# A change to a kernel

A Trainium2 kernel in raw Bass. Each change is traced through the code before it is run; then its result is given, and at the end why.

## The inputs

From the reference program:

~~~python
D_MODEL = 1024
BATCH = 1
SEQ = 512
DEPTH = 2
HEAD_DIM = 64
A_Q_HEADS = 8
A_KV_HEADS = 2
WINDOW = 128
ROPE_DIM = HEAD_DIM // 4
ROPE_THETA = 500000.0
B_HEADS = 4
B_DK = 64
B_DV = 64
C_HEADS = 4
C_DK = 64
C_DV = 64
CONV_WIDTH = 4
CHUNK = 64
D_FF = -(-8 * D_MODEL // (3 * 256)) * 256
D_MIX = A_Q_HEADS * HEAD_DIM + B_HEADS * B_DV + C_HEADS * C_DV
C_CONV_CH = C_HEADS * (2 * C_DK + C_DV)
IN_SIZES = (A_Q_HEADS * HEAD_DIM, A_KV_HEADS * HEAD_DIM, A_KV_HEADS * HEAD_DIM,
            B_HEADS * B_DK, B_HEADS * B_DK, B_HEADS * B_DV, B_HEADS * B_DV,
            C_CONV_CH, C_HEADS * C_DV, C_HEADS, C_HEADS)
D_IN = sum(IN_SIZES)
NORM_EPS = 1e-6
SSD_EXPAND = 2
SSD_INNER = SSD_EXPAND * D_MODEL
SSD_HEAD_DIM = 64
SSD_HEADS = SSD_INNER // SSD_HEAD_DIM
SSD_GROUPS = 4
SSD_STATE = 128
SSD_CONV = 5
SSD_CHUNK = 128
SSD_CONV_CH = SSD_INNER + 2 * SSD_GROUPS * SSD_STATE
DIFF_HEAD_DIM = 64
DIFF_HEADS = D_MODEL // (2 * DIFF_HEAD_DIM)
Q_BLOCK = 128
def setup_inputs(seed=0):
    out = dict(first_inputs(seed))
    for name, value in second_inputs(seed + 1).items():
        if name != "x":
            out[name + "_2"] = value
    return out
def setup_inputs(seed=0):
    import zlib
    import numpy as np
    out = dict(_drawn_inputs(seed))
    spreads = {}
    factors = {'attn_q_norm': 8.0,
     'attn_k_norm': 8.0,
     'attn_sinks': 8.0,
     'hgrn_out_norm': 6.538,
     'gdn_out_norm': 8.0,
     'norm_ffn': 2.742,
     'mem_2': 6.445,
     'conv_b_2': 64.0,
     'd_skip_2': 200.0,
     'ssd_norm_w_2': 200.0,
     'diff_lam_2': 8.0,
     'diff_norm_w_2': 64.0,
     'w_mem_kv_2': 6.172,
     'w_br_cross_2': 6.148,
     'gate_b_2': 8.0,
     'ln_g_2': 3.986,
     'ln_b_2': 3.894}
    for name, (base, spread) in spreads.items():
        noise = np.random.default_rng([zlib.crc32(name.encode()), seed]).standard_normal(out[name].shape)
        drawn = base * np.exp(spread * noise) if base else spread * noise
        out[name] = __import__('jax').numpy.asarray(drawn.astype(out[name].dtype))
    for name, factor in factors.items():
        out[name] = (out[name] * factor).astype(out[name].dtype)
    return out
~~~

## The kernel

This version passes the check below. Parts that the changes do not touch are left out, as marked.

~~~python
import math
from contextlib import ExitStack
import concourse.bass as bass
from concourse import mybir
F32 = mybir.dt.float32
F32R = mybir.dt.float32r
I32 = mybir.dt.int32
ALU = mybir.AluOpType
ACT = mybir.ActivationFunctionType
AX = mybir.AxisListType.X
D = 1024
S = 512
FF = 2816
ALPHA = 4.0 ** 0.25
TWO_PI = 2.0 * math.pi
RING = 3
NSP = 4
KS = 2
# ... lines 19 to 21 left out
EARLY = 16
# ... lines 23 to 56 left out
class Engine:
# ... lines 58 to 60 left out
    def wait_ge(self, *marks):
        for mark in marks:
            if mark is not None and self.known.get(mark[0], 0) < mark[1]:
                self.e.wait_ge(mark[0].handle, mark[1])
                self.known[mark[0]] = mark[1]
    def now(self):
        return (self.done, self.done.n) if self.done.n else None
    def own(self):
# ... lines 69 to 86 left out
class Vector(Engine):
    def tt(self, o, a, b, op, par=False):
        if not par:
            self.own()
        self.e.tensor_tensor(o, a, b, op).then_inc(*self.done.up())
        return self.now()
    def ts(self, o, a, s1, s2, op0, op1=None, par=False):
        if not par:
            self.own()
        if op1 is None:
# ... lines 97 to 100 left out
    def stt(self, o, a, s1, b, op0, op1, par=False):
        if not par:
            self.own()
        self.e.scalar_tensor_tensor(out=o, in0=a, scalar=s1, in1=b, op0=op0, op1=op1).then_inc(*self.done.up())
        return self.now()
    def red(self, o, a, op, par=False):
        if not par:
            self.own()
        self.e.tensor_reduce(o, a, AX, op).then_inc(*self.done.up())
        return self.now()
    def rec(self, o, a, par=False):
        if not par:
            self.own()
        self.e.reciprocal(o, a).then_inc(*self.done.up())
        return self.now()
    def cp(self, o, a, par=False):
        if not par:
            self.own()
        self.e.tensor_copy(o, a).then_inc(*self.done.up())
        return self.now()
    def zero(self, o):
        self.own()
# ... lines 123 to 126 left out
    def scan(self, o, a, b, par=False):
        if not par:
            self.own()
# ... lines 130 to 134 left out
    def bn_stats(self, o, a):
        self.own()
        self.e.bn_stats(o, a).then_inc(*self.done.up())
        return self.now()
    def bn_aggr(self, o, a):
        self.own()
        self.e.bn_aggr(o, a).then_inc(*self.done.up())
        return self.now()
class Scalar(Engine):
    def act(self, o, a, f, scale=1.0, bias=None, acc=None, par=False):
        if not par:
            self.own()
        kw = dict(scale=scale)
        if bias is not None:
            kw["bias"] = bias
        if acc is not None:
# ... lines 151 to 154 left out
        return self.act(o, a, ACT.Copy, par=par)
class Dma(Engine):
    def move(self, sem, out, in_):
        if sem.n:
            self.wait_ge((sem, sem.n))
        self.e.dma_start(out, in_).then_inc(*sem.up(16))
        return (sem, sem.n)
# ... lines 162 to 171 left out
class Block:
    def __init__(self, key, w, n0, nw, kt, x, ev, nt=4, by_token=True, ns=512, ready=(), before=None, after=None,
                 fence=False, ks=KS, m0=0, pool="gemm", cost_ev=(0.7, 0)):
        self.key, self.w, self.n0, self.nw, self.kt, self.x, self.ev = key, w, n0, nw, kt, x, ev
        self.nt, self.by_token, self.ns, self.ready = nt, by_token, ns, ready
        self.before, self.after, self.fence = before or {}, after or {}, fence
        self.cost = 1 if isinstance(x, tuple) else 2
        self.ks, self.m0, self.pool, self.cost_ev = ks, m0, pool, cost_ev
        self.pairs = by_token and nw == 256 and pool == "main"
        self.chunks = [("gemm", self, k0) for k0 in range(0, kt, ks)]
    def tile(self, m):
        return ((self.key, m // 2 * 2), m % 2 * 256) if self.pairs else ((self.key, m), 0)
class Ada:
    def __init__(self, l, nb, scr, last=None):
        self.key, self.l, self.nb, self.scr, self.fence, self.cost = ("ada", l, nb), l, nb, scr, False, 0
        self.ks, self.nw = KS, 512
        self.last = last
        self.chunks = [("ada", self, k0) for k0 in range(0, 8, KS)]
# ... lines 190 to 217 left out
def program(nc, T, out):
    ctx = ExitStack()
    with ctx:
# ... lines 221 to 229 left out
        with nc.sbuf_tensor("HTh", [128, 8, S], F32R) as hh, nc.sbuf_tensor("HTl", [128, 8, S], F32R) as hl:
            HT = (hh, hl)
        HF = sb("HF", [128, 2, 4096])
        SPL = [(sb(f"sph{i}", [128, KS, 512], F32R), sb(f"spl{i}", [128, KS, 512], F32R)) for i in range(NSP)]
        RG = [sb(f"ring{i}", [128, KS, 512]) for i in range(RING)]
# ... lines 235 to 248 left out
        Zd = nc.dram_tensor("zd", (4, 128, 2048), F32, kind="Internal").ap()
        Gd = nc.dram_tensor("gd", (4, 128, 3072), F32, kind="Internal").ap()
        Dg = nc.dram_tensor("dgd", (4, 128, 1024), F32, kind="Internal").ap()
        Cg = nc.dram_tensor("cgd", (4, 128, 1024), F32, kind="Internal").ap()
        GTd = nc.dram_tensor("gtd", (2, 2048), F32, kind="Internal").ap()
        KVd = nc.dram_tensor("kvd", (2, 128, 4096), F32, kind="Internal").ap()
        Xd = nc.dram_tensor("xd", (128, 4, 1024), F32, kind="Internal").ap()
        banks = [ctx.enter_context(nc.psum_tensor(f"ps{i}", [128, 512], F32)) for i in range(8)]
        pe_done, dve_done, act_done, pool_done, sp_done = [sem(n) for n in (
            "pe_done", "dve_done", "act_done", "pool_done", "sp_done")]
        ld = {n: sem(f"ld_{n}") for n in ("cst", "pos", "x", "c", "c1", "nf", "xsave", "xback", "r1", "gtb", "gtrow", "gtrow2",
                                          "mem", "kv", "c2", "r2", "gateb", "z0", "z1", "dg", "cg", "lng", "lnb")}
        ring_in = [sem(f"ring_in{i}") for i in range(RING)]
        early_in = [sem(f"early_in{i}") for i in range(EARLY)]
# ... lines 263 to 266 left out
        at = Marks()
        bank_of, plans, past = {}, {}, set()
        POOLS = dict(gemm=(0, 1, 2, 3), side=(4, 5, 6, 7), main=(0, 1), gdn=(2, 3), att=(4, 5), hgrn=(6, 7), xm=(2,), wout=(0, 1, 6, 7),
# ... lines 270 to 283 left out
        def ar(off, *shape, of=None):
            n = 1
            for s in shape:
                n *= s
            assert off + n <= ARENA, (off, n)
            v = (AR if of is None else of)[:, off:off + n]
            if len(shape) == 2:
                v = v.rearrange("p (a b) -> p a b", a=shape[0])
            elif len(shape) == 3:
                v = v.rearrange("p (a b c) -> p a b c", a=shape[0], b=shape[1])
            return v
# ... lines 295 to 301 left out
        def weave(q, phase, main, sides, gates=(), chain=(), turn=1 << 30):
            gens = {name: gen for name, gen, _, _ in sides}
            gens["main"] = main
            if phase in plans:
                for name in plans[phase]:
                    next(gens[name], None)
                for name, gen in gens.items():
                    assert next(gen, "end") == "end", (phase, name, q.name)
                return
            plan, over, count, load = [], set(), {}, dict(dve=q.t, act=q.t)
            due, slot, gates = {}, 0, dict(gates)
            def step(name):
                plan.append(name)
                said = next(gens[name], "end")
                if said == "end":
                    over.add(name)
                    return
                count[name] = count.get(name, 0) + 1
                d, a = (said or (0, 0))[:2]
                load["dve"] = max(load["dve"], q.t) + d
                load["act"] = max(load["act"], q.t) + a
                due[name] = max(load["dve"] if d else q.t, load["act"] if a else q.t) + 0.3
            def met(cond):
                if isinstance(cond, tuple):
                    return cond[0] in over or count.get(cond[0], 0) >= cond[1]
                return slot >= cond
            def can():
                out = []
                for n, _, after, first in sides:
                    if n not in over and all(x in over for x in after):
                        c = first.get(count.get(n, 0), 0) if isinstance(first, dict) else first
                        if all(met(x) for x in (c if isinstance(c, list) else [c])):
                            out.append((due.get(n, 0), n))
                return out
            def pick(ready):
                return min(ready, default=(0, None))[1]
            def go_on():
                ready = can()
                who = pick(ready)
                q.t = max(q.t, dict((n, d) for d, n in ready)[who])
                step(who)
            def soon(names, when):
                return pick([(d, n) for d, n in can() if d <= when and n in names])
            others = [n for n, _, _, _ in sides if n not in chain]
            while "main" not in over:
                if slot >= turn:
                    who = soon(chain, q.t + SLACK)
                    if who is None and plan[-1] not in others:
                        who = soon(others, q.t + SLACK)
                    if who is None and all(met(x) for x in gates.get(slot, ())):
                        who = "main"
                    if who is None:
                        go_on()
                        continue
                    step(who)
                    slot += who == "main"
                    continue
                for name, n in gates.get(slot, ()):
                    while name not in over and count.get(name, 0) < n:
                        go_on()
                step("main")
                slot += 1
                for _ in range(STEPS):
                    who = pick([(d, n) for d, n in can() if d <= q.t + SLACK])
                    if who is None:
                        break
                    step(who)
            slot = 1 << 30
            while len(over) < len(gens):
                go_on()
            plans[phase] = plan
        groups, order, then, turned = {}, [], {}, {}
        def group(name, items, warm=0):
            g = dict(items=items, warm=warm, ahead=lookahead(items, warm), base=len(order))
            for n, (kind, b, k0) in enumerate(items):
                c = dict(kind=kind, b=b, k0=k0, id=len(order))
                if kind == "gemm":
                    c["ws"] = n_split[0]
                    n_split[0] += 1
                    if b.cost == 2:
                        c["xs"] = n_split[0]
                        n_split[0] += 1
# ... lines 384 to 402 stand in the diff
            return at["run", split_of[n - NSP]] if n >= NSP else None
        def x_of(c):
            b = c["b"]
            return b.x[:, c["k0"]:c["k0"] + b.ks, 0:b.ns]
        def act_ready(a, c):
            b = c["b"]
            if c["kind"] == "ada":
                return
            a.wait_ge(at["ring", c["id"]], spare(c["ws"]))
            hi, _ = halves_of(c["ws"], b.ks, b.nw)
            at["hi", c["id"]] = a.cp(hi, ring(c), par=True)
            if b.cost == 2:
                a.wait_ge(*[at[k] for k in (b.ready(c["k0"]) if callable(b.ready) else b.ready)], spare(c["xs"]))
                hi, _ = halves_of(c["xs"], b.ks, b.ns)
                at["xhi", c["id"]] = a.cp(hi, x_of(c), par=True)
        def dve_ready(v, c):
            b = c["b"]
            if c["kind"] == "ada":
                acc = b.scr[0]
                v.wait_ge(at["ring", c["id"]])
                if c["k0"] == 0:
                    v.wait_ge(at[b.last] if b.last else None)
                for k in range(c["k0"], c["k0"] + KS):
                    w = ring(c)[:, k - c["k0"], :]
                    if k == 0:
                        v.ts(acc, w, cond[:, 0:1], None, ALU.mult)
                    else:
                        v.stt(acc, w, cond[:, k:k + 1], acc, ALU.mult, ALU.add)
                at["ring_read", c["id"]] = v.now()
                if c["k0"] + KS == 8:
                    at["adasum", b.l, b.nb] = v.now()
                return
            hi, lo = halves_of(c["ws"], b.ks, b.nw)
            v.wait_ge(at["hi", c["id"]])
            at["lo", c["id"]] = at["ring_read", c["id"]] = v.tt(lo, ring(c), hi.bitcast(F32), ALU.subtract, par=True)
            if b.cost == 2:
                hi, lo = halves_of(c["xs"], b.ks, b.ns)
                v.wait_ge(at["xhi", c["id"]])
                at["xlo", c["id"]] = v.tt(lo, x_of(c), hi.bitcast(F32), ALU.subtract, par=True)
        READY = dict(act=act_ready, dve=dve_ready)
        def warm_up(q, name, first, end):
            g = groups[name]
            for n in range(first, end):
                READY[q.name](q, order[g["base"] + n])
        def main_pe(pe, name):
            g = groups[name]
            for n in range(len(g["items"])):
                c = order[g["base"] + n]
                b, k0 = c["b"], c["k0"]
                load_d = sum(1.25 * max(order[g["base"] + j]["b"].cost, 1) for j in g["ahead"][n])
                if c["kind"] == "ada":
                    if k0 + KS == 8:
                        bank = take(pe, b.key)
                        pe.wait_ge(at["adasum", b.l, b.nb])
                        acc = b.scr[0]
                        if b.nb // 2 in (2, 5):
                            pe.mm(bank[:, :], [(ones, acc)])
                        else:
                            for j in range(4):
                                pe.mm(bank[:, j:j + 1], [(acc[:, j * 128:(j + 1) * 128], ones[:, 0:1])])
                        at["ada", b.l, b.nb] = pe.now()
                    at["run", c["id"]] = pe.now()
                    yield (load_d, 0)
                    continue
                wh, wl = halves_of(c["ws"], b.ks, b.nw)
                if b.cost == 2:
                    xh, xl = halves_of(c["xs"], b.ks, b.ns)
                else:
                    xh, xl = [z[:, k0:k0 + b.ks, 0:b.ns] for z in b.x]
                pe.wait_ge(at["lo", c["id"]])
                if n < 8 // b.ks and name in turned:
                    if n == 0:
                        first_products(pe, b, wh, wl, xh, xl, name)
                        at["run", c["id"]] = pe.now()
                        for m in range(b.nt):
                            yield (load_d * (m == 0), load_d * (m == 0))
                        continue
                    for _ in range(b.ks):
                        next(turned[name], None)
                if b.cost == 2:
                    pe.wait_ge(at["xlo", c["id"]])
                elif callable(b.ready):
                    pe.wait_ge(*[at[k] for k in b.ready(k0)])
                elif k0 == 0:
                    pe.wait_ge(*[at[k] for k in b.ready])
                for m in range(b.nt):
                    held, c0 = b.tile(m)
                    bank = take(pe, held, b.pool) if k0 == 0 and c0 == 0 else bank_of[held]
                    o = bank[:, c0:c0 + (b.nw if b.by_token else b.ns)]
# ... lines 492 to 496 left out
                    for k in range(b.ks):
                        for w, x in ((wh, xh), (wh, xl), (wl, xh)):
                            l, r = (x[:, k, ms], w[:, k, :]) if b.by_token else (w[:, k, ms], x[:, k, :])
                            ins = pe.e.matmul(o, l, r, start=k0 == 0 and i == 0 and not b.pairs,
                                              stop=k0 + b.ks == b.kt and i == 3 * b.ks - 1 and (c0 > 0 or not b.pairs))
# ... lines 502 to 504 left out
                    if k0 + b.ks == b.kt:
                        at[b.key, m] = pe.now()
                    if m == b.nt - 1:
                        at["run", c["id"]] = pe.now()
                    d, a = b.cost_ev if k0 + b.ks == b.kt else (0, 0)
                    yield (load_d * (m == 0) + d, load_d * (m == 0) + a)
        def main_of(q, name):
            g = groups[name]
            for n in range(len(g["items"])):
                c = order[g["base"] + n]
                b, k0 = c["b"], c["k0"]
                if k0 == 0 and c["kind"] == "gemm" and q.name in b.before:
                    b.before[q.name](q)
                if q.name in READY:
                    for j in g["ahead"][n]:
                        READY[q.name](q, order[g["base"] + j])
                    if n == len(g["items"]) - 1 and name in then and q.name == "act":
                        warm_up(q, then[name], 0, 2)
                if c["kind"] == "ada":
                    if k0 + KS == 8 and q.name in ADA:
# ... lines 525 to 527 left out
                for m in range(b.nt):
                    if k0 + b.ks == b.kt and q.name in b.ev:
                        bank, c0 = b.tile(m)
                        for mm in (m - 1, m) if c0 else () if b.pairs else (m,):
                            _, cc = b.tile(mm)
                            o = bank_of[bank][:, cc:cc + (b.nw if b.by_token else b.ns)]
                            q.wait_ge(at[b.key, m])
                            freed = b.ev[q.name](q, b.m0 + mm, o)
                        if (c0 or not b.pairs) and freed is not None:
                            at["free", bank] = freed
                    if k0 + b.ks == b.kt and m == b.nt - 1 and q.name in b.after:
# ... lines 539 to 542 left out
        def ada_dve(v, b):
# ... lines 544 to 546 left out
            v.wait_ge(at["ada", b.l, b.nb])
# ... lines 548 to 557 left out
        def ada_pool(p, b):
            row, part = b.scr[1], b.nb // 2
            if part in (2, 5):
                n0 = (part // 3) * 1024 + (b.nb % 2) * 512
                p.wait_ge(at["adasum", b.l, b.nb], (gt_stored, gt_stored.n) if gt_stored.n else None)
                at["gtb", b.l, b.nb] = p.move(ld["gtb"], row, T["gtb"][b.l][n0:n0 + 512].partition_broadcast(128))
                p.wait_ge(at["gtsum", b.l, b.nb])
                at["gt", b.l, part // 3] = p.move(gt_stored, GTd[b.l:b.l + 1, n0:n0 + 512], row[0:1, :])
# ... lines 566 to 578 left out
        def start_sp(s):
            at["in", "c"] = s.move(ld["c"], cc, T["c"])
            at["in", "c1"] = s.move(ld["c1"], c1s[:, :, :], T["c1"].rearrange("l p n -> p l n"))
        def later_sp(s, n):
            if n == 4:
                at["in", "cst"] = s.move(ld["cst"], cst[:, :], T["cst"][:, 0:K_NF])
            elif n == 6:
                at["in", "x"] = s.move(ld["x"], X[:, :, :], T["x"].rearrange("o (m p) d -> p (o m) d", p=128))
            elif n == EARLY:
                at["in", "pos"] = s.move(ld["pos"], pos[:, :], T["pos"])
        def start_pool(p):
            at["in", "nf"] = p.move(ld["nf"], NF, T["cst"][:, K_NF:NK])
# ... lines 591 to 637 left out
        def norm0(q):
            key = ("mix", 0)
# ... lines 640 to 643 left out
            elif q.name == "act":
# ... lines 645 to 650 left out
            elif q.name == "dve":
# ... lines 652 to 699 left out
        def first_products(pe, b, wh, wl, xh, xl, key):
            outs = []
            for m in range(b.nt):
                name, c0 = b.tile(m)
                bank = take(pe, name, b.pool) if c0 == 0 else bank_of[name]
                outs.append(bank[:, c0:c0 + (b.nw if b.by_token else b.ns)])
# ... lines 706 to 708 left out
            for k in range(b.ks):
# ... lines 710 to 717 left out
            for _ in range(b.ks):
                next(turned[key], None)
        def ht_act(a, key, scale, bias, scr, marks=None):
            for k in range(8):
# ... lines 722 to 724 left out
                if scale is None:
                    a.wait_ge(at[key, "htt", k])
                    f = bank_of[key, "ht", k][:, :]
                elif k % 2:
# ... lines 729 to 737 left out
        def ht_dve(v, key, scale, bias, scr):
            for k in range(8):
# ... lines 740 to 742 left out
                if scale is None:
                    f = bank_of[key, "ht", k][:, :]
                elif k % 2 == 0:
# ... lines 746 to 751 left out
                if scale is None:
                    at["free", (key, "ht", k)] = at[key, "htl", k]
        O_ATT, O_HG, O_C = 0, 7680, 7680 + 9344
        O_MIX = O_C + 516 + 3072 + 1024
        MIX = ar(O_MIX, 8, 512)
# ... lines 757 to 772 left out
        def ht_ready(key, ks):
            return lambda k0: [(key, "hth", k0 + ks - 1), (key, "htl", k0 + ks - 1)]
        def mix_blocks(l):
            W = T["w_in"][l]
            HTR, HT2 = ht_ready(("mix", l), 4), ht_ready(("mix", l), 2)
# ... lines 778 to 821 left out
            def mk_out(p):
                p.wait_ge(at["mk", l])
                at["mk_stored", l] = p.move(kv_stored, KVd[l, :, 0:2048], KVs)
            def mv_out(p):
                p.wait_ge(at["mv", l])
                at["mv_stored", l] = p.move(kv_stored, KVd[l, :, 2048:4096], KVs)
            by4 = dict(ks=4, pool="main")
# ... lines 829 to 845 left out
        def slot_after(name, key):
            n = 0
            for kind, b, k0 in groups[name]["items"]:
                n += 1 if kind == "ada" else b.nt
                if b.key == key and k0 + (KS if kind == "ada" else b.ks) == (8 if kind == "ada" else b.kt):
# ... lines 851 to 853 left out
        def mem_pool(p, l):
            p.wait_ge(at["pv", l, 7], at["kv", l])
            at["mem", l] = p.move(ld["mem"], MT_, T["memT"])
# ... lines 857 to 1030 left out
        def hgrn_act(a, l):
            a.wait_ge(at["hz", l])
            a.own()
# ... lines 1034 to 1058 left out
            a.own()
# ... lines 1060 to 1079 left out
        def hgrn_dve(v, l):
# ... lines 1081 to 1112 left out
            v.own()
# ... lines 1114 to 1184 left out
        def hgrn_pe(pe, l):
# ... lines 1186 to 1216 left out
            for c in range(6):
                if c < 4:
# ... lines 1219 to 1225 left out
                    for h in HO:
                        pr, ti = (h % 2) * 64, h // 2
                        hs = slice(64 * h, 64 * h + 64)
                        if h == 1:
                            pe.own()
# ... lines 1231 to 1256 left out
        def finish_act(a, l, which, m, tile0, gain):
            if l == 0:
                a.wait_ge(at["gt", 0, 0], at["ada", 0, 9])
# ... lines 1260 to 1343 left out
        def inv_pe(pe, l):
# ... lines 1345 to 1366 left out
            for m in range(4):
                bank = take(pe, ("nw", l, m), pool("state"))
# ... lines 1369 to 1381 left out
            for m in range(5):
                if m < 4:
                    SG = SGs[m % 2]
                    pe.wait_ge(at["sgo", l, m])
                    for h in HO:
                        pr, ti = (h % 2) * 64, h // 2
                        if h == 1:
                            pe.own()
# ... lines 1390 to 1394 left out
                if m < 4:
# ... lines 1396 to 1402 left out
                    for h in HO:
                        pr, ti = (h % 2) * 64, h // 2
                        hs = slice(64 * h, 64 * h + 64)
                        if h == 1:
                            pe.own()
# ... lines 1408 to 1413 left out
        def values_pe(pe, l, m):
            bank = take(pe, ("vn", l, m), "vn")
            pe.wait_ge(at["nw", l], at["qt", l])
# ... lines 1417 to 1500 left out
        def conv1_dve(v, l):
# ... lines 1502 to 1504 left out
            v.own()
# ... lines 1506 to 1519 left out
        def gdn_dve(v, l):
# ... lines 1521 to 1561 left out
            for m in range(4):
# ... lines 1563 to 1567 left out
                if which:
                    v.own()
# ... lines 1570 to 1579 left out
            v.own()
# ... lines 1581 to 1589 left out
        def inv_dve(v, l):
# ... lines 1591 to 1605 left out
            v.own()
            for m in range(4):
                v.wait_ge(at["nw_t", l, m])
                at["nw", l] = at["free", ("nw", l, m)] = v.ts(NW[:, m, :], bank_of["nw", l, m][:, 0:256], -1.0, None, ALU.mult,
# ... lines 1610 to 1635 left out
        def mixers(q, l):
# ... lines 1637 to 1640 left out
            name = ("mix", l)
# ... lines 1642 to 1647 left out
            fs = f.get(q.name, [idle] * 7 if q.name == "sp" else [idle] * 5 + [mem_pool, back_pool])
            out = [(n, g(q, l), x, s) for (n, x, s), g in zip(starts, fs)]
            if l == 0:
                g = dict(pe=angles_pe, dve=angles_dve, act=angles_act).get(q.name, idle)
                out.append(("angles", g(q, l), (), {0: 4, 1: 6, 2: 8, 3: 10, 4: 12}))
            return out
        def back_pool(p, l):
            p.wait_ge(at["vn_t", l, 3], at["mv_stored", l])
            at["xback", l] = p.move(ld["xback"], X[:, :, :], Xd)
# ... lines 1657 to 1659 left out
        def mix_gates(l):
            k = ("mix", l)
# ... lines 1662 to 1677 left out
        def residual_pool(p, l, g, gt, marks):
            p.wait_ge(*[at[x] for x in marks], at["gt", l, g])
            at[("res", l, g), "gate"] = p.move(ld["gtrow" if g == 0 else "gtrow2"], gt,
                                               GTd[l, g * 1024:g * 1024 + 1024].partition_broadcast(128))
        def ffn_blocks(l):
            HTR = ht_ready(("ffn", l), KS)
# ... lines 1684 to 1696 left out
            for nb in range(6):
                nw = min(512, FF - nb * 512)
                out.append(Block(("gate", l, nb), T["w_gate"][l], nb * 512, nw, 8, HT, dict(act=gate_act(4 * nb)), nt=nw // 128,
                                 by_token=False, ready=HTR))
                out.append(Block(("up", l, nb), T["w_up"][l], nb * 512, nw, 8, HT, dict(dve=up_dve(4 * nb)), nt=nw // 128,
# ... lines 1702 to 1709 left out
        def ada_chunks(which, off):
            scr = [ar(off + 512 * i, 512) for i in range(4)]
            out = []
            for n, (l, nb) in enumerate(which):
                out.append(Ada(l, nb, scr[n % 3:n % 3 + 1] + scr[3:], ("ada",) + which[n - 3] if n > 2 else None))
            return chunks(out)
        def plan_first(l):
            w_in, mem = mix_blocks(l)
            extra = []
            if l == 0:
                group(("ada0",), ada_chunks([(0, nb) for nb in (0, 2, 1, 3)], 14336))
                extra = ada_chunks([(0, nb) for nb in range(4, 10)], O_MIX + 2048)
# ... lines 1722 to 1724 left out
            wout = [Block(("wo", l, nb), T["w_out"][l], nb * 512, 512, 8, MIX, rs(nb), pool="wout",
                          ready=lambda k0: mixed[max(0, k0 // 2 - 1)]) for nb in range(2)]
            group(("mix", l), w_in[:3] + braid(w_in[3:], extra) + chunks(mem) + chunks(wout), 3)
# ... lines 1728 to 1732 left out
            group(("ffn", l), both, 3)
            then["mix", l] = ("ffn", l)
            then["ffn", l] = ("proj", 0) if l else ("mix", 1)
        def r1_in(p, l):
            at["r1", l] = p.move(ld["r1"], r1, T["r1"][l].partition_broadcast(128))
        def first(q, l):
            k = ("mix", l)
            old = [("in", "x")] * 4 if l == 0 else [(("res", 0, 1), "x", m) for m in range(4)]
            if q.name == "pool":
# ... lines 1742 to 1744 left out
                at["xsave", l] = q.move(ld["xsave"], Xd, X[:, :, :])
            if l == 0:
                weave(q, ("ada0",), main(q, ("ada0",)), [("norm", norm0(q), (), 0)],
# ... lines 1748 to 1758 left out
            elif q.name == "act":
# ... lines 1760 to 1765 left out
            elif q.name == "pe":
                ht_begin(q, k, xn, [(k, "xn", m) for m in (0, 1, 2, "half", 3)])
            weave(q, k, main(q, k), mixers(q, l), mix_gates(l), CHAIN, slot_after(k, ("hvb", l, 1)))
            k = ("ffn", l)
# ... lines 1770 to 1772 left out
            elif q.name == "act":
                norm_act(q, k, [(("res", l, 0), "x", m) for m in range(4)])
                ht_act(q, k, mods[:, 32:40], mods[:, 24:32], scr, mod_marks(6))
            elif q.name == "pe":
                ht_begin(q, k, xn, [(k, "xn", m) for m in (0, 1, 2, "half", 3)])
            elif q.name == "pool":
# ... lines 1779 to 1813 left out
        def proj_blocks(l):
            W = T["w_in_2"][l]
            HTR = ht_ready(("proj", l), KS)
# ... lines 1817 to 1826 left out
            def stores(dst, n0, kind, n):
                def act(a, m, p):
                    i = (n + m) % 3
                    g = STG[:, i, :]
                    if kind == "silu":
# ... lines 1832 to 1836 left out
                def dve(v, m, p):
                    i = (n + m) % 3
                    g = STG[:, i, :]
                    if kind == "silu":
# ... lines 1841 to 1850 left out
                def pool(p, m, _):
                    i = (n + m) % 3
                    p.wait_ge(at["stg_d", l, n + m])
                    at["stg", l, n + m] = p.move(stored[i], dst[m, :, n0:n0 + 512], STG[:, i, :])
                return dict(act=act, dve=dve, pool=pool)
            def gate_in_pool(nb):
                def before(p):
                    p.wait_ge(at["gateb_free", l, nb])
                    at["gateb", l, nb * 512] = p.move(ld["gateb"], GBL,
# ... lines 1860 to 2026 left out
        def ssd_act(a, l):
            u = AL.rearrange("p a b -> p (a b)")
            a.wait_ge(at["dt", l], at["r2", l])
            a.own()
# ... lines 2031 to 2188 left out
        def gated_act(a, l):
            for g in range(4):
# ... lines 2191 to 2193 left out
                for k in (4 * g, 4 * g + 2):
                    a.wait_ge(at["yt_t", l, k])
                    a.own()
# ... lines 2197 to 2211 left out
        def layer_in(p, l):
            at["c2", l] = p.move(ld["c2"], c2[:, :], T["c2"][l])
            at["r2", l] = p.move(ld["r2"], r2[:, :], T["r2"][l].partition_broadcast(128))
        def branch(l, which, w, kt, x, bufs, marks, scaled):
            nbuf = len(bufs)
            key = ("br", l, which)
            def load(p, j):
                nb, m = j // 4, j % 4
                at[key, "gate", j] = p.move(gate_in[j % nbuf], bufs[j % nbuf],
                                            Gd[m, :, which * 1024 + nb * 512:which * 1024 + nb * 512 + 512])
            def pool_before(p):
                if which == 2:
                    p.wait_ge(at["cs", l, 3, 1], at["cs", l, 2, 1], at["co", l, 3, 1], at["co", l, 2, 1])
                    at["xback2", l] = p.move(ld["xback"], X[:, :, :], Xd)
                    at["lng", l] = p.move(ld["lng"], LNG, T["lng"][l].partition_broadcast(128))
                    at["lnb", l] = p.move(ld["lnb"], LNB, T["lnb"][l].partition_broadcast(128))
# ... lines 2228 to 2230 left out
                if which == 1:
                    p.wait_ge(at[("br", l, 0), "merged", 7], at[(("br", l, 0), 1), 3], *[at["stg", l, 32 + j] for j in range(8)])
                    at["cgin", l] = p.move(ld["cg"], OC, Cg.rearrange("m p n -> p m n"))
# ... lines 2234 to 2372 left out
        def dnorm_pool(p, l):
            for nb in range(2):
                p.wait_ge(at["ds", l, 16 * nb + 15, 1], *[at["stg", l, 24 + 4 * nb + m] for m in range(4)])
                at["dgin", l, nb] = p.move(ld["dg"], DGb[nb], Dg[:, :, nb * 512:(nb + 1) * 512].rearrange("m p n -> p m n"))
                p.wait_ge(at["od_t", l, 16 * nb + 15], at["mv_stored", l])
                at["kvin", l, nb] = p.move(ld["kv"], MKV[:, :, 512 * nb:512 * nb + 512],
# ... lines 2379 to 2463 left out
        def cross_dve(v, l, i):
            PX, PXT, mx, su = cross_bufs(i)
            for m in (i, i + 2):
# ... lines 2467 to 2479 left out
                v.own()
# ... lines 2481 to 2580 left out
        def side(q, **f):
            return f.get(q.name, EMPTY)
# ... lines 2583 to 2625 left out
            gate(b0 - 4, "gated", 99)
            gate(b0, "turns", 99)
            b1, b2 = slot_after(k, (("br", l, 0), 1)), slot_after(k, (("br", l, 1), 1))
            gate(b1 - 4, "dnorm", 5)
            gate(b1 + 4, "dnorm", 99)
            gate(b2 - 4, "cross_t", 99)
            b3 = slot_after(k, (("br", l, 2), 1))
            gate(b3, "mgt", 2)
            gate(b3 + 8, "mgt", 99)
            return out
        def second(q, l):
            k = ("proj", l)
            scr = ar(0, 2, 512)
            old = [(("res", 1, 1), "x", m) for m in range(4)] if l == 0 else [("xnorm", 0, m) for m in (0, 1, 2, "half", 3)]
            gain, bias = (None, None) if l == 0 else [c2[:, C2[n]:C2[n] + 8] for n in ("lng", "lnb")]
            if q.name == "pool":
                q.wait_ge(*[at[x] for x in (old if l == 0 else [("x_out", 0, m) for m in range(4)])])
                at["xsave2", l] = q.move(ld["xsave"], Xd, X[:, :, :])
            elif q.name == "dve":
                q.wait_ge(at["c2", l], at["r2", l])
                ht_dve(q, k, gain, bias, scr)
                q.ts(hw2, c2[:, 0:144], 0.5, None, ALU.mult)
                for z in CV:
                    q.zero(z[:, 0:2])
                    at["cv0", l] = q.zero(z[:, 514:516])
            elif q.name == "act":
                q.wait_ge(at["c2", l], at["r2", l])
                ht_act(q, k, gain, bias, scr, lambda k: [])
            elif q.name == "pe":
                ht_begin(q, k, X, old)
            rest = side(q, pe=rest_pe, dve=finish_x)(q, 0)
            weave(q, k, main(q, k), second_sides(q, l) + [("rest", rest, (), 0)] * l, second_gates(l))
            if l and q.name == "dve":
                for _ in finish_x(q, 1):
                    pass
        def rest_pe(pe, l):
            for _ in range(4):
                yield (2.4, 0)
        def finish_x(v, l):
            v.wait_ge(at["lng", l], at["lnb", l])
            for m in range(4):
                v.wait_ge(at["xnorm", l, m], None if l else at[("proj", 1), "htt", 7])
                v.tt(X[:, m, :], X[:, m, :], LNG, ALU.mult, par=True)
                at["x_out", l, m] = v.tt(X[:, m, :], X[:, m, :], LNB, ALU.add)
                yield
        for l in range(2):
            plan_first(l)
        for l in range(2):
            plan_second(l)
        def pe_program(e):
            pe = Tensor("pe", e, pe_done)
            start_pe(pe)
            for l in range(2):
                first(pe, l)
            for l in range(2):
                second(pe, l)
        def dve_program(e):
            v = Vector("dve", e, dve_done)
            start_dve(v)
            for l in range(2):
                first(v, l)
            for l in range(2):
                second(v, l)
        def act_program(e):
            a = Scalar("act", e, act_done)
            start_act(a)
            for l in range(2):
                first(a, l)
            for l in range(2):
                second(a, l)
        def pool_program(e):
            p = Dma("pool", e, pool_done)
            start_pool(p)
            for l in range(2):
                first(p, l)
            for l in range(2):
                second(p, l)
        def sp_program(e):
            s = Dma("sp", e, sp_done)
            start_sp(s)
# ... lines 2706 to 2717 stand in the diff
                s.move(out_stored[m], out.rearrange("o (m p) d -> p (o m) d", p=128)[:, m, :], X[:, m, :])
            s.wait_ge(*[(x, x.n) for x in (*out_stored, *stored, gt_stored, kv_stored)])
        for run in (pe_program, dve_program, act_program, pool_program, sp_program):
            run(Dry())
        at.counting = False
        totals = [s.n for s in sems]
        lane.update(dict.fromkeys(POOLS, 0))
        held_by.clear()
        past.clear()
        for s in sems:
            s.n = 0
        block = ctx.enter_context(nc.Block())
        block.tensor(pe_program)
        block.vector(dve_program)
        block.scalar(act_program)
        block.gpsimd(pool_program)
        block.sync(sp_program)
        assert totals == [s.n for s in sems]
def constants():
    import numpy as np
    r = np.arange(128)
    s, t = r[:, None], r[None, :]
    k = np.zeros((128, NK), np.float32)
    k[:, K_ID:K_ID + 128] = np.eye(128)
    k[:, K_U:K_U + 128] = s <= t
    k[:, K_L:K_L + 128] = s >= t
    k[:, K_NF:K_NF + 128] = np.where(s <= t, 0.0, -1e30)
    k[:, K_NB:K_NB + 128] = np.where(s >= t, 0.0, -1e30)
    k[:, K_ONE:K_ONE + 128] = 1.0
    k[:, K_AM:K_AM + 128] = np.where(t > s, 0.0, -1e30)
    for i in range(7):
        b = 1 << i
        k[:, K_LV + 128 * i:K_LV + 128 * i + 128] = (t // b == s // b + 1) & (t // (2 * b) == s // (2 * b))
    k[:, K_F8:K_F8 + 8] = 500000.0 ** (-np.arange(8, dtype=np.float64) * 2.0 / 16)
    k[:, K_F32:K_F32 + 32] = 10000.0 ** (-np.arange(0, 64, 2, dtype=np.float64) / 64)
    return k
def layout(i):
    import numpy as np
    cols = lambda v: np.ascontiguousarray(np.asarray(v).reshape(-1, 128).T)
    a = {k: np.asarray(v) for k, v in i.items()}
    o = {"cst": constants(), "x": a["x"], "c": cols(a["c"]),
         "pos": np.concatenate([cols(a["positions"]), cols(a["positions_2"])], 1)}
    c1, r1, c2, r2, gtb = [], [], [], [], []
    for l in range(2):
        conv = a["gdn_conv_w"][l].reshape(4, 6, 128).transpose(2, 1, 0).reshape(128, 24)
        hg, gd = a["hgrn_out_norm"][l], a["gdn_out_norm"][l]
        gain = np.stack([np.tile(hg, 2)] * 2 + [np.tile(gd, 2)] * 2, 1)
        c1.append(np.concatenate([cols(a["norm_mix"][l]), cols(a["norm_ffn"][l]), cols(a["ada_b"][l]),
                                  cols(a["hgrn_lb_logits"][0]), cols(a["hgrn_lb_logits"][1]), conv, gain], 1))
        r1.append(np.concatenate([a["attn_q_norm"][l], a["attn_k_norm"][l], a["attn_sinks"][l],
                                  a["gdn_a_log"][l], a["gdn_dt_bias"][l]]))
        cv2 = a["conv_w_2"][l].reshape(5, 24, 128).transpose(2, 1, 0).reshape(128, 120)
        c2.append(np.concatenate([cv2, cols(a["conv_b_2"][l]), cols(a["ssd_norm_w_2"][l]),
                                  cols(a["diff_norm_w_2"][l]), cols(a["ln_g_2"][0]), cols(a["ln_b_2"][0])], 1))
        r2.append(np.concatenate([a["dt_bias_2"][l].ravel(), a["a_log_2"][l].ravel(), a["d_skip_2"][l],
                                  a["diff_lam_2"][l].ravel()]))
        gtb.append(np.concatenate([a["ada_b"][l][2048:3072], a["ada_b"][l][5120:6144]]))
    o.update(c1=np.stack(c1), r1=np.stack(r1), c2=np.stack(c2), r2=np.stack(r2), gtb=np.stack(gtb))
    for n in ("ada_w", "w_in", "w_gate", "w_up", "w_down", "w_in_2", "w_br_ssd_2", "w_br_diff_2", "w_br_cross_2",
              "w_out_2"):
        o[n] = a[n]
    o["w_mem"] = a["w_mem_kv_2"]
    wo = a["w_out"]
    top = wo[:, 0:512].reshape(2, 2, 4, 64, 1024).transpose(0, 2, 1, 3, 4).reshape(2, 512, 1024)
    o["w_out"] = np.concatenate([top, wo[:, 512:]], 1)
    o["memT"] = np.ascontiguousarray(a["mem_2"][0].T.reshape(8, 128, 256).transpose(1, 0, 2))
    o["gateb"] = a["gate_b_2"].reshape(2, 3072)
    o["lng"], o["lnb"] = a["ln_g_2"], a["ln_b_2"]
    return o
def kernel(**inputs):
    import numpy as np
    import concourse.bacc as bacc
    from concourse.bass_utils import run_bass_kernel_spmd as run
    nc = bacc.Bacc("TRN2", target_bir_lowering=False, num_devices=1)
    arrays, T = {}, {}
    for name, v in layout(inputs).items():
        v = np.ascontiguousarray(v)
        arrays["in_" + name] = v
        T[name] = nc.dram_tensor("in_" + name, v.shape, mybir.dt.from_np(v.dtype), kind="ExternalInput").ap()
    out = nc.dram_tensor("out_0", (1, S, D), F32, kind="ExternalOutput").ap()
# ... lines 2798 to 2800 left out
~~~

## The check

Each version is built for the chip and then run in the instruction-level simulator with its race detector on. The run must end, and the outputs must be finite and agree with the reference within bounds. A version can fail by a data race, a semaphore race, a deadlock, NaN or inf, wrong values, a read of memory that it has not written, or a refusal by the build. The simulator fills memory that was never written with NaN and refuses most reads of bytes that still belong to an earlier tile.

## Change 1, to the kernel above

~~~diff
--- before.py
+++ after.py
@@ -384,19 +384,29 @@
                     for k in ("ws", "xs"):
                         if k in c:
                             split_of[c[k]] = len(order)
+                if len(order) < EARLY:
+                    place = True, len(order)
+                elif kind == "ada":
+                    place = True, landed["ada"] % 8
+                    landed["ada"] += 1
+                else:
+                    place = False, landed["gemm"] % RING
+                    landed["gemm"] += 1
+                c["place"], c["prev"] = place, user_of.get(place)
+                user_of[place] = len(order)
                 order.append(c)
             groups[name] = g
-        n_split, split_of = [0], {}
+        n_split, split_of, user_of, landed = [0], {}, {}, dict(ada=0, gemm=0)
         def view(z, ks, cols):
             if ks == KS:
                 return z[:, :, 0:cols]
             return z.rearrange("p a b -> p (a b)").rearrange("p (a b) -> p a b", a=ks)[:, :, 0:cols]
         def ring(c):
-            i = c["id"]
-            if i < EARLY:
+            own, i = c["place"]
+            if own:
                 z = HFx[:, 1024 * i:1024 * i + 1024] if i < 8 else AR[:, 1024 * i - 2048:1024 * i - 1024]
                 return z.rearrange("p (a b) -> p a b", a=KS)
-            return view(RG[i % RING], c["b"].ks, c["b"].nw)
+            return view(RG[i], c["b"].ks, c["b"].nw)
         def halves_of(n, ks, cols):
             return [view(SPL[n % NSP][j], ks, cols) for j in range(2)]
         def spare(n):
@@ -2706,12 +2716,14 @@
             for c in order:
                 b, k0 = c["b"], c["k0"]
                 later_sp(s, c["id"])
-                s.wait_ge(at["ring_read", c["id"] - RING] if c["id"] >= EARLY + RING else None)
+                s.wait_ge(at["ring_read", c["prev"]] if c["prev"] is not None else None)
+                if c["kind"] == "ada" and c["id"] > groups["ffn", 0]["base"]:
+                    s.wait_ge(at[("wo", 0, 0), 3])
                 if c["kind"] == "ada":
                     w, n0 = T["ada_w"][b.l], b.nb * 512
                 else:
                     w, n0 = b.w, b.n0
-                at["ring", c["id"]] = s.move(early_in[c["id"]] if c["id"] < EARLY else ring_in[c["id"] % RING], ring(c),
+                at["ring", c["id"]] = s.move((early_in if c["place"][0] else ring_in)[c["place"][1]], ring(c),
                                              w[k0 * 128:(k0 + b.ks) * 128, n0:n0 + b.nw].rearrange("(k p) n -> p k n", p=128))
             for m in range(4):
                 s.wait_ge(at["x_out", 1, m])
~~~

### Trace

1. Hunks in order.
- Hunk 1, `group`: each chunk gets `c["place"]`, a pair (own?, index), and `c["prev"]`, the last chunk at that place. New names are `user_of` and `landed`.
- Hunk 1, `ring`: it reads the place. `own` means HFx slots 0..7 or AR columns 6144..14335; otherwise `RG[i]`.
- Hunk 2, `sp_program`: the reuse wait names `prev`. Ada chunks with id above the base of `("ffn", 0)` also wait on `at[("wo", 0, 0), 3]`. The DMA semaphore is `early_in[i]` or `ring_in[i]`.

2. Names. `user_of` and `landed` are assigned in `program` after `def group` and before any printed call: `plan_first` runs far below. The closures resolve. `groups["ffn", 0]` is filled by `plan_first(0)` before any engine program, so the lookup holds. The key `at[("wo", 0, 0), 3]` matches `at[b.key, m] = pe.now()` with `nt=4`, and `pe_program` is the first dry run.

3. First ids. Group `("ada0",)` has four `nb` values, each with chunks at k0 = 0, 2, 4, 6, so 16 chunks with ids 0..15. That equals EARLY. They take (True, 0..15), the same columns as before, with `prev` None. No gemm chunk is early, so a `ks=4` gemm never meets the KS-shaped `own` view.

4. First gemm chunks. They take (False, 0), (False, 1), (False, 2) with `prev` None. The RG tiles have no earlier printed user, since all 16 early chunks went elsewhere. The fourth gemm takes RG[0] with `prev` equal to the first gemm. SP waits for its `ring_read`, which is the DVE `lo` subtract. DVE first waited for `at["hi", id]`, so the ACT read of that slot is also complete. Both readers close before the DMA overwrites.

5. Ada chunks in the first mix. `extra` covers nb 4..9, so 24 chunks. The first takes (True, 0) with `prev` = id 0, the eighth (True, 7) with `prev` = id 7, the ninth (True, 0) with `prev` = the first extra. Each waits for a `ring_read` set by `at["ring_read", c["id"]] = v.now()`, recorded after the DVE reads, so the mark covers the old data. The last extra takes 23 % 8 = 7.

6. Can an index leave its list? `landed["ada"] % 8` is below EARLY = 16, and `landed["gemm"] % RING` is below 3. HFx spans 2 x 4096 = 8192 columns, assuming it flattens HF; slot 7 ends at 8192. Each ada chunk is KS x 512 = 1024 columns, which matches.

7. Are semaphores reused safely? `early_in[0]` goes 16 at id 0, 32 at the first extra, 48 at the ninth. `Dma.move` executes `if sem.n: self.wait_ge((sem, sem.n))` before another increment, so two DMAs in flight never share one count. The Trainium skill's DMA page warns that partial increments from two transfers could meet a wait; this wait excludes that. `ring_in` behaves alike with three semaphores.

8. Does the looser reuse wait create a cycle? Formerly chunk n waited for n-3 of any kind. Now a gemm waits for the third gemm back and an ada for the eighth ada back or an older one. Those are the same or older chunks, so SP is never held for a newer one. After ada0, each wait names a chunk processed earlier in group order.

9. Does the added wait create one? SP stops at the first qualifying ada of `("ffn", 0)` until PE ends `wo` nb 0, m 3. All mix chunks, those of `wo` nb 1 included, precede it in `order` and have been issued. What `wo` nb 0 needs is its own ring chunks, `mixed` marks and banks. The ACT warm-up of two ffn chunks happens at the last item of mix, in `wo` nb 1, after ACT has prepared `wo` nb 0. Even if ACT waits there for a load held behind the ada, PE can finish nb 0 and release SP. No cycle appears in printed lines.

10. Is `>` rather than `>=` a hole? It would be if the first ffn item were an ada. The lines that build `both` are left out. A gemm first makes the comparison exact; this cannot be settled from the print.

11. Who else uses HF? This is the new exposure. Before, HFx held only weights 0..7, consumed in ada0; now it receives 24 chunks during mix 0 and more during ffn 0. For ffn 0, `at[("wo", 0, 0), 3]` is reached after ACT has waited for the `mixed` marks and MIX has been read. That orders the loads behind mixer work leading to those marks. For mix 0, the extras are braided with `w_in[3:]`, ahead of `mem` and `wout`; any mixer tensor in HF would have to start after the last extra is read. The lines giving HF its other names are left out, so a conflict is not shown.

12. Can the ada arithmetic see the wrong data? `dve_ready` waits `at["ring", id]`, now the mark of `early_in`, and reads `ring(c)` through the same place. The accumulator handover by `b.last` is untouched, and the row used by `ada_pool` is separate scratch. The values cannot change unless HF is shared.

13. ADA work and the weave. `READY`, `ahead` and the yields are unchanged, so instruction order on PE, DVE and ACT stays as it was. Only the SP waits and destinations differ, and the `later_sp` calls still key on ids 4, 6 and 16.

14. Weighing. Names, indices, semaphore counts, ring reuse and the wait graph close on printed lines. The riskiest new access is the DMA of ada weights into HFx: slot reuse is closed by `s.wait_ge(at["ring_read", c["prev"]]...)`, and the ffn loads additionally by the `wo` wait. What remains is an HF user during mix 0 in lines not printed, which would show first as a data race. The forecast is a pass, with that as the main reservation.

Verdict before the run: it passes the check (chance of passing: 64 in 100).

### Result

The version failed with a data race.

~~~text
RaceCondition: Single-core race (core 0)
WRITE(HTh) without proper synchronization with prior op WRITE(HF) that updates early_in0 to 32, but this WRITE only waited on early_in0 >= 16. The prior op is SDMA packets on HWDGE queue of SP (qSPDynamicHW) engines 0,1,2,3,4,5,6,7,8,9,10,11,12,13,14,15 (#25 on engine 0).
Prior Instruction I-34333 :  SP DMACopy wait:S[early_in0]>=16 out=[dt.float32@HF_set:[[8192, 128], [512, 2], [1, 512]]] in=[dt.float32@in_ada_w_set+2048:[[6144, 128], [786432, 2], [1, 512]]] queue=qSPDynamicHW mode=Copy oob_is_err=True cce_op=AluOpType.bypass single_packet=False ant_dge_precooked=True  update:S[early_in0]+=16
Current Instruction I-28583 : ACT Activation wait:S[dve_done]>=49 out=[dt.float32r@HTh_set:[[4096, 128], [1, 512]]] in=[dt.float32@arena_set+4096:[[25732, 128], [1, 512]], 0, 1, 0] func=ActivationFunctionType.Copy  update:S[act_done]++1
~~~

## Why change 1 failed

Another version passed the same check. Against the failing version:

~~~diff
--- before.py
+++ after.py
@@ -384,29 +384,35 @@
                     for k in ("ws", "xs"):
                         if k in c:
                             split_of[c[k]] = len(order)
-                if len(order) < EARLY:
-                    place = True, len(order)
+                if name[0] == "ada0":
+                    place = "start", len(order)
                 elif kind == "ada":
-                    place = True, landed["ada"] % 8
-                    landed["ada"] += 1
+                    place = name[0], landed[name[0]] % (2 if name[0] == "mix" else 5)
                 else:
-                    place = False, landed["gemm"] % RING
-                    landed["gemm"] += 1
+                    place = "ring", landed["ring"] % RING
+                landed[place[0]] += 1
                 c["place"], c["prev"] = place, user_of.get(place)
                 user_of[place] = len(order)
                 order.append(c)
             groups[name] = g
-        n_split, split_of, user_of, landed = [0], {}, {}, dict(ada=0, gemm=0)
+        n_split, split_of, user_of = [0], {}, {}
+        landed = dict(start=0, mix=0, ffn=0, ring=0)
         def view(z, ks, cols):
             if ks == KS:
                 return z[:, :, 0:cols]
             return z.rearrange("p a b -> p (a b)").rearrange("p (a b) -> p a b", a=ks)[:, :, 0:cols]
         def ring(c):
-            own, i = c["place"]
-            if own:
+            where, i = c["place"]
+            if where == "ring":
+                return view(RG[i], c["b"].ks, c["b"].nw)
+            if where == "start":
                 z = HFx[:, 1024 * i:1024 * i + 1024] if i < 8 else AR[:, 1024 * i - 2048:1024 * i - 1024]
-                return z.rearrange("p (a b) -> p a b", a=KS)
-            return view(RG[i], c["b"].ks, c["b"].nw)
+            else:
+                z = ar((O_MIX if where == "mix" else 16384) + 1024 * i, 1024)
+            return z.rearrange("p (a b) -> p a b", a=KS)
+        def landing_sem(c):
+            where, i = c["place"]
+            return ring_in[i] if where == "ring" else early_in[i + dict(start=0, mix=0, ffn=2)[where]]
         def halves_of(n, ks, cols):
             return [view(SPL[n % NSP][j], ks, cols) for j in range(2)]
         def spare(n):
@@ -2717,13 +2723,15 @@
                 b, k0 = c["b"], c["k0"]
                 later_sp(s, c["id"])
                 s.wait_ge(at["ring_read", c["prev"]] if c["prev"] is not None else None)
-                if c["kind"] == "ada" and c["id"] > groups["ffn", 0]["base"]:
+                if c["place"][0] == "mix":
+                    s.wait_ge(at["ring_read", c["place"][1]])
+                elif c["place"][0] == "ffn":
                     s.wait_ge(at[("wo", 0, 0), 3])
                 if c["kind"] == "ada":
                     w, n0 = T["ada_w"][b.l], b.nb * 512
                 else:
                     w, n0 = b.w, b.n0
-                at["ring", c["id"]] = s.move((early_in if c["place"][0] else ring_in)[c["place"][1]], ring(c),
+                at["ring", c["id"]] = s.move(landing_sem(c), ring(c),
                                              w[k0 * 128:(k0 + b.ks) * 128, n0:n0 + b.nw].rearrange("(k p) n -> p k n", p=128))
             for m in range(4):
                 s.wait_ge(at["x_out", 1, m])
~~~

HF is HT under another name. `with nc.sbuf_tensor("HTh", ...) as hh, nc.sbuf_tensor("HTl", ...) as hl:` closes after `HT = (hh, hl)`, so the next line, `HF = sb("HF", [128, 2, 4096])`, takes the freed bytes. HTh and HTl are 8 x 512 = 4096 columns each, and HF is 8192. The message confirms the overlap: the conflicting writes name HTh and HF.

`place = True, landed["ada"] % 8` sends the first extra chunk (nb 4, source offset 2048) to `HFx[:, 0:1024]`, which is HTh for k 0 and 1. SP waits only for `ring_read` of id 0 and, in `Dma.move`, for that slot's first landing. ACT's write of HTh k 0 waits on `dve_done>=49` and so covers only the first landing, `early_in0` at 16. Nothing orders it against the landing that brings 32.

The rule comes from the code and message: writes to shared bytes need an order.

The repair's `ring` uses HFx only for "start" chunks. Mix chunks go to two slots at O_MIX = 21636, up to 23684, where the scratch begins; ffn chunks occupy 16384 to 21504. `landing_sem` and the SP waits follow the new places. This is a cure. A chip would be harmed: the DMA page gives the completion semaphore as the ordering a kernel has, and either order spoils weights or activations.

The trace in hindsight. Step 11 named HF as the new exposure, then closed it with "The lines giving HF its other names are left out, so a conflict is not shown." That is false. The HTh/HTl `with` and the HF line after it are printed, and leaving the context frees the bytes. The `w_in` blocks of mix 0 are set up in `mix_blocks` with the `ht_ready` marks of HT, so an ada chunk landing there while they run collides with live data.

Step 5 checked the ada chunks only against the previous chunk in the same slot, not against other tensors on those bytes. Step 12's "The values cannot change unless HF is shared" left its condition untested. Step 14 is false where it places the remaining HF user "in lines not printed" and counts the `wo` wait as closing the ffn loads. Step 11 also took the `wo` wait as cover for ffn 0, but `gate` and `up` blocks read HT afterwards, so the same conflict stands there (not run). The passing version moves those chunks to the arena.

In the original kernel only ids below 8 used HFx. They are consumed in `("ada0",)`, and ACT's `dve_done` wait likely covers those reads before HT is written.

To carry over. When a change reuses a start-up buffer later in a kernel, find what shares its bytes: a tensor allocated in a `with` that closes before the next allocation, yet kept under a name, is still live at the same address. Ordering the new uses among themselves is not enough.
